# A change to a kernel

A Trainium2 kernel in raw Bass. Each change is traced through the code before it is run; then its result is given, and at the end why.

## The inputs

From the reference program:

~~~python
D_MODEL = 1024
BATCH = 1
SEQ = 512
DEPTH = 1
POOL_WIDTH = D_MODEL // 2
POOL_WINDOWS = (2, 4, 8, 16)
N_POOL_GROUPS = len(POOL_WINDOWS)
POOL_GROUP = POOL_WIDTH // N_POOL_GROUPS
HEAD_DIM = 64
N_HEADS = (D_MODEL // 2) // HEAD_DIM
N_KV = 2
HEADS_PER_KV = N_HEADS // N_KV
Q_WIDTH = N_HEADS * HEAD_DIM
KV_WIDTH = N_KV * HEAD_DIM
CMP_STRIDE = 16
CMP_BLOCK = 2 * CMP_STRIDE
CMP_HIDDEN = 4 * HEAD_DIM
SLC_BLOCK = 64
N_SELECT = 16
WINDOW = 512
Q_BLOCK = SLC_BLOCK
ALIBI_MAX = 8.0
MIX_SIZES = (POOL_WIDTH, Q_WIDTH, KV_WIDTH, KV_WIDTH, KV_WIDTH, KV_WIDTH, KV_WIDTH, KV_WIDTH, 3 * N_HEADS, 2 * D_MODEL)
MIX_IN = sum(MIX_SIZES)
V_SLOTS = (3, 5, 7)
D_FF = 2816
ALPHA = (2.0 * DEPTH) ** 0.25
BETA = (8.0 * DEPTH) ** -0.25
LN_EPS = 1e-5
NEG = -1e30
FORCE = 1e9
kernel_name = 'hybrid_pool_nsa_macaron_block'
~~~

The reference program's inputs, by name, type and shape:

~~~text
x: float32 [1, 512, 1024]
c: float32 [1, 1024]
ln_in_g: float32 [1024]
ln_in_b: float32 [1024]
w_ada: float32 [1, 1024, 9216]
b_ada: float32 [1, 9216]
ffn1_w_in: float32 [1, 1024, 5632]
ffn1_w_out: float32 [1, 2816, 1024]
ln1_g: float32 [1, 1024]
ln1_b: float32 [1, 1024]
w_mix_in: float32 [1, 1024, 3864]
pool_w: float32 [1, 4, 128, 128]
pool_scale: float32 [1, 512]
cmp_pos_k: float32 [1, 32, 64]
cmp_k_w1: float32 [1, 2048, 256]
cmp_k_w2: float32 [1, 256, 64]
cmp_pos_v: float32 [1, 32, 64]
cmp_v_w1: float32 [1, 2048, 256]
cmp_v_w2: float32 [1, 256, 64]
w_branch_a: float32 [1, 512, 1024]
w_branch_b: float32 [1, 512, 1024]
w_mix_out: float32 [1, 1024, 1024]
ln2_g: float32 [1, 1024]
ln2_b: float32 [1, 1024]
ffn2_w_in: float32 [1, 1024, 5632]
ffn2_w_out: float32 [1, 2816, 1024]
ln3_g: float32 [1, 1024]
ln3_b: float32 [1, 1024]
~~~

## The kernel

This version passes the check below. Parts that the changes do not touch are left out, as marked.

~~~python
import math
from contextlib import ExitStack
import numpy as np
import concourse.bass as bass
from concourse import mybir
F32 = mybir.dt.float32
F32R = mybir.dt.float32r
ALU = mybir.AluOpType
ACT = mybir.ActivationFunctionType
AX = mybir.AxisListType
P = 128
D = 1024
T = 512
KT = D // P
# ... lines 15 to 28 left out
ALPHA = 2.0 ** 0.25
# ... lines 30 to 45 left out
C_BADA, C_LNG, C_LNB, C_PSCALE, C_C = 0, 72, 104, 136, 140
N_COLS = 148
# ... lines 48 to 63 left out
ROW_BANK = {1: [7, 5], 2: [7, 1], 3: [7]}
# ... lines 65 to 81 left out
AHEAD = 2
WARM, WARM_SUMS, WARM_AGAIN = 9, 1, 2
X_LOADS = [(0, 2), (2, 4), (4, 6), (6, 7), (7, 8)]
X_LOAD_OF = [0, 0, 1, 1, 2, 2, 3, 4]
SQ_ACT = [2, 4, 6]
SQ_DVE = [m for m in range(KT) if m not in SQ_ACT]
# ... lines 88 to 101 left out
O_SCR = O_ACC + 3 * 4096
O_REGION = O_SCR + 4 * 2048
# ... lines 104 to 110 left out
def part(h):
    return slice(HALF * h, HALF * h + HALF)
# ... lines 113 to 119 left out
def build(nc, xT, cols, ada_w, ada1, ffn_in, ffn_out, mix_w, pool_w, branch_w, mixout_w,
          w1, w2, pos, ident_in, dist_in, cbias_in, cmask_in, icnt_in, out):
    with ExitStack() as ctx:
# ... lines 123 to 125 left out
        X = at("X", [P, KT, T], O_X)
# ... lines 127 to 134 left out
        scr = at("scr", [P, 4, T], O_SCR)
        hh = at("hh", [P, KT, T], O_ADARAW)
        hbuf = at("hbuf", [P, KT, T], O_REGION + 20480)
# ... lines 138 to 141 left out
        R = O_REGION
        cpad = at("cpad", [P, KT, 32], R + 86016)
# ... lines 144 to 182 left out
        colv = at("colv", [P, N_COLS], o + 1536)
        ada = at("ada", [P, 72], o + 2144)
        mod = at("mod", [P, 6, 8], o + 2432)
        cact = at("cact", [P, 8], o + 2624)
# ... lines 187 to 197 left out
        psum = ctx.enter_context(nc.psum_tensor("psum", [P, 8, T], F32))
        def bank(n, w=T):
            return psum[:, n, 0:w]
        def sem(name):
            return ctx.enter_context(nc.semaphore(name))
# ... lines 203 to 205 left out
        x_landed = [sem(f"x_landed{i}") for i in range(len(X_LOADS))]
# ... lines 207 to 211 left out
        cols_landed = sem("cols_landed")
# ... lines 213 to 219 left out
        c_tanh = sem("c_tanh")
# ... lines 221 to 227 left out
        dve_chain = sem("dve_chain")
        act_chain = sem("act_chain")
        s_added = sem("s_added")
        q_added = sem("q_added")
        sq_done = sem("sq_done")
        x_squared = sem("x_squared")
        x_squared_act = sem("x_squared_act")
        h0_made = sem("h0_made")
        h0_hi = sem("h0_hi")
        stats_ready = sem("stats_ready")
        stats_small = sem("stats_small")
        rows_ready = sem("rows_ready")
        rows_copied = sem("rows_copied")
        cpad_made = sem("cpad_made")
        x_summed = sem("x_summed")
        x_sums_taken = sem("x_sums_taken")
        x_stats = sem("x_stats")
        first_rows = sem("first_rows")
        first_rows_taken = sem("first_rows_taken")
# ... lines 247 to 252 stand in the diff
        last_parts = sem("last_parts")
        tokens_act = sem("tokens_act")
        tokens_dve = sem("tokens_dve")
        turned_back = sem("turned_back")
        last_act = sem("last_act")
        last_dve = sem("last_dve")
        first_half_out = sem("first_half_out")
        last_squared = sem("last_squared")
        last_summed = sem("last_summed")
        last_mean = sem("last_mean")
        last_centre = sem("last_centre")
        last_turned = sem("last_turned")
        pool_centred = sem("pool_centred")
        pool_xhat = sem("pool_xhat")
        cmp_turned = sem("cmp_turned")
        cmp_hidden_T = sem("cmp_hidden_T")
        var_done = sem("var_done")
        std_done = sem("std_done")
        mod_ready = sem("mod_ready")
        scaled = sem("scaled")
        xhat_done = sem("xhat_done")
# ... lines 274 to 348 left out
        def _(sp):
# ... lines 350 to 409 left out
            for i, (a, z) in enumerate(X_LOADS):
                sp.dma_start(X[:, a:z, :], xT[:, a:z, :]).then_inc(x_landed[i], 16)
            sp.dma_start(colv[:, :], cols[:, :]).then_inc(cols_landed, 16)
            sp.dma_start(ident[:, :], ident_in[:, :]).then_inc(ident_landed, 16)
            for kind, i in FIRST_LOADS:
                if kind == "half":
                    cols_ = slice(512 * i, 512 * i + 512)
                    sp.dma_start(raw[:, 0, cols_], ffn_in[0, 0, 0, :, cols_]).then_inc(raw_landed[0] if i else half_landed, 16)
# ... lines 418 to 454 left out
                for q in range(2 * (i % 3), 2 * (i % 3) + 2):
                    ada_unit("mix", i // 3, q)
            for m in range(1, KT):
                p = B_MIXOUT + m
                panel(p, mixout_w[m, :, :], slot=p % 2)
            feed_forward(2)
            for i, m in enumerate(range(KT)):
                sp.wait_ge(first_half_out, i + 1)
                sp.dma_start(out[m, :, part(0)], X[:, m, part(0)]).then_inc(out_stored, 16)
            for i in range(KT // 2):
                sp.wait_ge(last_act, i + 1)
                sp.wait_ge(last_dve, i + 1)
                sp.dma_start(out[2 * i:2 * i + 2, :, part(1)].rearrange("m p t -> p m t"),
                             X[:, 2 * i:2 * i + 2, part(1)]).then_inc(out_stored, 16)
            sp.wait_ge(out_stored, 16 * (KT + KT // 2))
        @block.gpsimd
        def _(gp):
            gp.memset(ones[:, :], 1.0).then_inc(memset_done, 1)
# ... lines 473 to 478 stand in the diff
                                 ALU.subtract).then_inc(split_done, 1)
            def half_panel(p, h):
                if h == 0:
                    gp.wait_ge(split_hi, p + 1)
                cols_ = slice(512 * h, 512 * h + 512)
                gp.tensor_tensor(w_lo[:, p % 4, cols_], raw[:, p % 2, cols_], w_hi[:, p % 4, cols_].bitcast(F32),
                                 ALU.subtract).then_inc(split_done if h else half_split, 1)
            def own_split(i):
                p = OWN_FROM + i
                gp.wait_ge(split_hi, p + 1)
                gp.tensor_tensor(late_lo[:, i, :], raw[:, p % 2, :], late_hi[:, i, :].bitcast(F32),
                                 ALU.subtract).then_inc(split_done, 1)
            def splits(start, end):
                head, tail = -(-start // 4), end // 4
                if head >= tail:
                    for p in range(start, end):
                        split(p, p % 4)
                    return
                for p in range(start, 4 * head):
                    split(p, p % 4)
                with gp.Fori(head, tail) as it:
# ... lines 500 to 503 left out
            def whole_h():
                gp.wait_ge(h_low_dve, low_ready(1, 1, 0)[1])
                gp.tensor_tensor(hh[:, 0, :], h_hi[:, 0, :].bitcast(F32), h_lo[:, 0, :].bitcast(F32), ALU.add)
                gp.wait_ge(split_hi, P_GATE + 1)
                gp.tensor_tensor(hh[:, 5, part(0)], h_hi[:, 5, part(0)].bitcast(F32), h_lo[:, 5, part(0)].bitcast(F32),
                                 ALU.add).then_inc(split_done, 1)
            def alibi(j, heads=(0, 1)):
                if j >= 2:
                    gp.wait_ge(shifted, 16 * (j - 1))
                if j == 1:
                    gp.wait_ge(v_turned, 2)
                for hd in heads:
                    gp.tensor_scalar(abias[j % 2][:, hd, :], dist[:, :], 2.0 ** -(HPG * hd + j + 1), None,
                                     ALU.mult).then_inc(bias_made, 1)
            def normalize(u):
                for t in range(TT - 1):
                    gp.wait_ge(scales_made, 3 * u + 1 + t // 2)
                    for hd in range(2):
                        n = 8 * u + 2 * t + hd
                        pr = Pr[:, u % 2, hd, P_OFF[t]:P_OFF[t] + P * (t + 1)]
                        gp.tensor_scalar(pr, pr, pscl[:, n:n + 1], None, ALU.mult).then_inc(probs_pool, 1)
            def low(L, h, m):
                gp.wait_ge(h_hi_done, 8 + 16 * (L - 1) + 8 * h + m + 1)
                gp.tensor_tensor(h_lo[:, m, part(h)], hh[:, m, part(h)], h_hi[:, m, part(h)].bitcast(F32),
                                 ALU.subtract).then_inc(h_low_pool, 1)
            for L, end in ((1, B_MIX), (2, B_FFN2)):
                if L == 1:
                    for h in range(2):
                        gp.wait_ge(split_hi if h else first_hi, 1)
                        cols_ = slice(512 * h, 512 * h + 512)
                        gp.tensor_tensor(w_lo[:, 0, cols_], raw[:, 0, cols_], w_hi[:, 0, cols_].bitcast(F32),
                                         ALU.subtract).then_inc(split_done if h else first_lo, 1)
                    gp.wait_ge(split_done, 1 + SPLITS_DVE)
                    splits(1 + SPLITS_DVE, end + 2)
                    half_panel(end + 2, 0)
                if L == 2:
# ... lines 540 to 542 left out
                    gp.wait_ge(mixc_landed, 16 * 5)
# ... lines 544 to 572 left out
            gp.wait_ge(rows_copied, 3)
            for m in LAST_POOL:
                gp.tensor_tensor(X[:, m, part(0)], X[:, m, part(0)], scr[:, 3, 0:HALF],
                                 ALU.subtract).then_inc(pool_centred, 1)
            gp.wait_ge(rows_copied, 4)
            for i, m in enumerate(LAST_POOL):
                gp.wait_ge(pool_centred, i + 1)
                gp.tensor_tensor(X[:, m, part(0)], X[:, m, part(0)], scr[:, 3, HALF:], ALU.mult).then_inc(pool_xhat, 1)
        @block.tensor
        def _(pe):
            def product(o_, wslot, kk, xh, xl, first, last, w=(w_hi, w_lo)):
                ws = slice(kk * P, (kk + 1) * P)
# ... lines 585 to 599 left out
            def first_modulation_rows(k):
                b = 6 + k % 2
                pe.wait_ge(ada0_landed[k], 16)
                if k == 0:
                    pe.wait_ge(cpad_made, 1)
                if k >= 2:
                    pe.wait_ge(first_mod, k - 1)
                for r in range(KT):
                    q = r % 4
                    ins = pe.matmul(psum[32 * q:32 * q + 32, b, 0:2 * P], cpad[:, r, :],
                                    ada_first[k][:, r, :], start=(r < 4), stop=(r >= 4))
                ins.then_inc(first_rows, 1)
            def first_modulation_cols(k):
                b = 6 + k % 2
                pe.wait_ge(first_rows_taken, k + 1)
                for i in range(2):
                    ins = pe.transpose(psum[:, b, 2 * P + P * i:3 * P + P * i], arow[:, k, P * i:P * i + P],
                                       ident[:, :])
                ins.then_inc(first_cols, 1)
            def first_norm():
                part_of = inv[:, 2:3].broadcast_to([P, 32])
                pe.wait_ge(memset_done, 3)
                for i, (a, z) in enumerate(X_LOADS):
                    pe.wait_ge(x_landed[i], 16)
                    for m in range(a, z):
                        q = 32 * (m % 2)
# ... lines 626 to 637 stand in the diff
                for t in range(TT):
                    pe.wait_ge(x_sums_taken, 1 + t // 2)
                    ins = pe.transpose(psum[:, 1, t * P:(t + 1) * P], sqsum[:, t * P:(t + 1) * P], ident[:, :])
                ins.then_inc(x_stats, 1)
            def first_norm_row(i):
                pe.wait_ge(stats_small, i + 1)
                for t in range(TT):
                    ins = pe.transpose(psum[:, 2 + i, t * P:(t + 1) * P],
                                       st[:, (0, 5)[i], t:t + 1].broadcast_to([P, P]), ident[:, :])
                ins.then_inc(rows_ready, 1)
            def first_half_row(i):
                pe.wait_ge(stats_small if i else last_centre, 7 if i else 1)
                for t in range(2):
                    ins = pe.transpose(psum[:, (5, 7)[i], HALF * i + P * t:HALF * i + P * t + P],
                                       st[:, (7, 6)[i], t:t + 1].broadcast_to([P, P]), ident[:, :])
                ins.then_inc(rows_ready, 1)
            def last_norm():
                def turn(t, m, b, col):
                    return pe.transpose(psum[:, b, col:col + P], X[:, m, t * P:(t + 1) * P], ident[:, :])
                pe.wait_ge(var_done, 2 * 3)
                for i in range(2):
                    for t in (2, 3):
                        ins = pe.transpose(psum[:, SUM_BANK, HALF * i + P * (t - 2):HALF * i + P * (t - 1)],
                                           scr[:, i, t * P:(t + 1) * P], ident[:, :])
# ... lines 662 to 678 left out
                for m in range(KT):
# ... lines 680 to 682 left out
                    if BACK_BANK[m] == ROW_BANK[3][0]:
                        pe.wait_ge(xhat_done, 40 + len(LAST_DVE))
# ... lines 685 to 688 left out
            def turned_sums(L, h):
                late = len(LATE[L])
                for i, added in enumerate((sum_half, q_half)):
                    pe.wait_ge(added, ZH0[L] + late * (h + 1))
                    for t in range(2):
                        to = HALF * i + P * t
                        ins = pe.transpose(psum[:, SUM_BANK, to:to + P], scr[:, i, HALF * h + P * t:HALF * h + P * t + P],
# ... lines 696 to 730 left out
            def feed_forward(n):
                base, cb = in_base(n), chunk_base(n)
                def chunk(it, c2, b, taken=None):
                    c = 2 * it + c2
                    need(pe, hidden_made, cb + c - 1 if taken is None else taken)
                    for gu in range(2):
                        panel_over_h(base + 2 * c + gu, 2 * c2 + gu, b + gu)
                if n == 1:
                    for i in range(FIRST * KT):
                        k, m = divmod(i, FIRST)
                        if i == 0:
                            pe.wait_ge(first_lo, 1)
                            pe.wait_ge(h_hi_done, 1)
                            for b in range(2):
                                ws = slice(b * P, b * P + P)
                                pe.matmul(bank(b), w_hi[:, 0, ws], h_hi[:, 0, :], start=True, stop=False)
                                pe.matmul(bank(b), w_lo[:, 0, ws], h_hi[:, 0, :], start=False, stop=False)
                            pe.wait_ge(h_split, 1)
                            for b in range(2):
                                pe.matmul(bank(b), w_hi[:, 0, b * P:b * P + P], h_lo[:, 0, :], start=False, stop=False)
                        if i < 2:
# ... lines 752 to 763 stand in the diff
                        if i % 8 == 7:
                            ins.then_inc(panels_used, 1)
                    chunk(1, 1, 6, 0)
                    chunk(2, 0, 0, cb + 1)
                    chunk(2, 1, 2, cb + 2)
                else:
                    group(2)
                    pe.wait_ge(xhat_done, 40)
                    for k in range(KT):
                        if k % 4 == 0:
                            pe.wait_ge(split_done, base + GROUP + k // 4 + 1)
                        for gu in range(2):
                            ins = product(bank(gu), k // 4, 2 * (k % 4) + gu, h_hi[:, k, :], h_lo[:, k, :],
                                          k == 0, k == KT - 1)
                        if k % 4 == 3:
                            ins.then_inc(panels_used, 1)
                    chunk(1, 1, 6, 0)
# ... lines 781 to 817 left out
                            if h == 1 and kk == kn - 1:
                                ins.then_inc(panels_used, 1)
                            elif k == FT - 1:
                                ins.then_inc(half_made, 1)
                            if h == 1 and n == 1:
                                beside(1, 0, k)
                            elif h == 1 and k == LAST_SUMS_AT:
                                turned_sums(3, 0)
                            elif h == 1 and k in (LAST_MEAN_AT, LAST_ROWS_AT):
                                first_half_row(int(k == LAST_ROWS_AT))
                            k += 1
                if n == 2:
                    last_norm()
            pe.wait_ge(memset_done, 1)
            def busy(n, b=7):
                for i in range(n):
                    pe.matmul(psum[:, b, 0:P], ones[:, :], ones[:, :], start=True, stop=True)
            busy(WARM)
# ... lines 836 to 843 stand in the diff
            first_modulation_rows(1)
            busy(WARM_AGAIN, 1)
            feed_forward(1)
            pidx = {name: B_MIX + i for i, name in enumerate(MIX)}
            def k8_panel(name):
                n = MIX8.index(name)
                if name in ("q1", "q2"):
                    pe.wait_ge(kv_blocks, 4 if name == "q1" else 8)
                elif n > KT:
                    pe.wait_ge(act_evac, n - 3)
                elif name == "u3":
                    pe.wait_ge(xhat_done, 24)
                p = pidx[name]
                panel_over_h(p, p % 4, MIX_BANK[name])
            def gate_columns():
                pe.wait_ge(split_done, P_GATE + 1)
                for k in range(KT):
                    q = 32 * (k % 4)
# ... lines 862 to 887 left out
            for kt in range(HID_T):
                ins = pe.transpose(psum[:, 3, P * kt:P * kt + P], scr[:, 0, P * kt:P * kt + P], ident[:, :])
# ... lines 890 to 914 left out
            def score(u, t):
# ... lines 916 to 934 left out
                for hd in range(2):
                    rows = slice(64 * hd, 64 * hd + 64)
# ... lines 937 to 986 left out
            def weigh(u):
                j, br = PAIR_UNITS[u]
                r = 32 * j
                halves = (slice(0, 64), slice(64, 128))
# ... lines 991 to 1088 left out
        def _(act):
            chain = [0]
            def link(ins):
                chain[0] += 1
                ins.then_inc(act_chain, 1)
                act.wait_ge(act_chain, chain[0])
# ... lines 1095 to 1119 left out
            def square(L, m):
# ... lines 1121 to 1123 left out
                to = scr[:, 2 + m % 2, :]
                if L == 2:
                    to = bank(SQ_BANK + m % 2) if m else scr[:, 1, :]
                act.activation(to, X[:, m, :], ACT.Square).then_inc(sq_done, 1)
# ... lines 1128 to 1131 left out
            def norm():
# ... lines 1133 to 1136 left out
                def first_split(h):
                    act.wait_ge(raw_landed[0] if h else half_landed, 16)
                    cols_ = slice(512 * h, 512 * h + 512)
                    act.activation(w_hi[:, 0, cols_], raw[:, 0, cols_], ACT.Copy).then_inc(split_hi if h else first_hi, 1)
                first_split(0)
                def make_h(m):
                    act.wait_ge(xhat_done, m)
                    act.wait_ge(first_mod, m + 1)
                    act.activation(hbuf[:, m, :], X[:, m, :], ACT.Identity,
                                   bias=mod[:, 1, m:m + 1], scale=mod[:, 0, m:m + 1]).then_inc(h_made, 1)
                def make_hi(m):
                    act.wait_ge(h_made, m)
                    act.activation(h_hi[:, m, :], hbuf[:, m, :], ACT.Copy).then_inc(h_hi_done, 1)
                act.wait_ge(scaled, 1)
                act.activation(scr[:, 2, :], bank(2), ACT.Copy).then_inc(rows_copied, 1)
                act.wait_ge(first_scale, 1)
                link(act.activation(mod[:, 5, 0:1], psum[:, 6, 1:2], ACT.Identity, bias=mod[:, 1, 0:1],
                                    scale=colv[:, C_LNB:C_LNB + 1]))
                act.activation(mod[:, 1, 0:1], psum[:, 6, 0:1], ACT.Identity,
                               bias=mod[:, 5, 0:1]).then_inc(first_mod, 1)
                act.wait_ge(first_mod, 1)
                for h in range(2):
                    act.wait_ge(h0_made, h + 1)
                    act.activation(h_hi[:, 0, part(h)], psum[:, 4 + h, part(h)], ACT.Identity,
                                   bias=mod[:, 1, 0:1]).then_inc(h_hi_done if h else h0_hi, 1)
                act.activation(scr[:, 3, :], bank(3), ACT.Copy).then_inc(rows_copied, 1)
# ... lines 1163 to 1165 left out
                for m in range(KT):
# ... lines 1167 to 1172 left out
                    if m + AHEAD < KT:
                        first_row(m + AHEAD)
                act.wait_ge(mod_ready, 1)
                for m in range(KT):
                    scale_x(0, m)
            def scale_x(L, m):
                act.wait_ge(xhat_done, (8, 24, 40)[L])
                act.activation(X[:, m, :], X[:, m, :], ACT.Identity,
                               bias=mod[:, 3, m:m + 1], scale=mod[:, 2, m:m + 1]).then_inc(x_scaled, 1)
            def square_half(L, i, h):
# ... lines 1183 to 1187 left out
                to = psum[:, ROW_BANK[L][h], 0:HALF] if m == KT - 1 else scr[:, 2 + m % 2, part(h)]
                act.activation(to, X[:, m, part(h)], ACT.Square).then_inc(sq_half, 1)
            def norm_halves(L):
# ... lines 1191 to 1196 left out
                def make_first(h):
                    act.wait_ge(xhat_done, 8 + 16 * (L - 1) + 8 * h + 1)
                    act.activation(h_hi[:, 0, part(h)], X[:, 0, part(h)], ACT.Identity,
                                   bias=mod[:, 1, 0:1], scale=mod[:, 0, 0:1]).then_inc(h_hi_done, 1)
                def make(h, m):
                    act.wait_ge(xhat_done, 8 + 16 * (L - 1) + 8 * h + m + 1)
                    to = psum[:, LOW_BANK[L], 0:HALF] if m in LOW_DVE[h] else hh[:, m, part(h)]
                    act.activation(to, X[:, m, part(h)], ACT.Identity,
                                   bias=mod[:, 1, m:m + 1], scale=mod[:, 0, m:m + 1]).then_inc(h_made, 1)
# ... lines 1206 to 1216 left out
                act.wait_ge(mod_ready, L + 1)
# ... lines 1218 to 1247 left out
            def last_norm():
                b0 = ROW_BANK[3][0]
                def first_half(m):
                    if m in LAST_POOL:
                        act.wait_ge(pool_xhat, LAST_POOL.index(m) + 1)
                    else:
                        act.wait_ge(xhat_done, 40 + LAST_DVE.index(m) + 1)
                    act.activation(X[:, m, part(0)], X[:, m, part(0)], ACT.Identity,
                                   bias=mod[:, 3, m:m + 1], scale=mod[:, 2, m:m + 1]).then_inc(first_half_out, 1)
                square_half(3, 0, 0)
                act.wait_ge(var_done, 2 * 3)
                act.activation(psum[:, b0, 10:12], psum[:, b0, 8:10], ACT.Sqrt).then_inc(std_done, 1)
                for i in range(2):
                    act.wait_ge(rows_ready, 2 * 3 + 1 + i)
                    act.activation(scr[:, 3, part(i)], psum[:, (5, 7)[i], part(i)], ACT.Copy).then_inc(rows_copied, 1)
                act.wait_ge(mod_ready, 4)
# ... lines 1264 to 1266 left out
                for t in (2, 3):
                    act.activation(scr[:, 2, P * (t - 2):P * (t - 1)], psum[:, 5, P * (t - 2):P * (t - 1)], ACT.Square,
# ... lines 1269 to 1279 left out
                def second_half(m):
                    act.wait_ge(turned_back, m + 1)
                    act.activation(X[:, m, part(1)], psum[:, BACK_BANK[m], 0:HALF], ACT.Identity,
                                   bias=mod[:, 3, m:m + 1], scale=mod[:, 2, m:m + 1]).then_inc(last_act, 1)
# ... lines 1284 to 1290 left out
            def feed_forward(n):
                base, cb = in_base(n), chunk_base(n)
                def chunk(it, c2, b=None):
                    c = 2 * it + c2
                    if not (isinstance(c, int) and c == 0):
                        act.wait_ge(hidden_made, cb + c)
                        act.activation(act_hi[:, c - 1, :] if isinstance(c, int) else
                                       act_hi[:, bass.ds(c - 1, 1), :].rearrange("p o t -> p (o t)"),
                                       scr[:, 1 - c2, :], ACT.Copy).then_inc(act_hi_done, 1)
# ... lines 1300 to 1303 left out
                    act.activation(scr[:, c2, :], bank(2 * c2 if b is None else b), ACT.Tanh,
# ... lines 1305 to 1317 left out
                    chunk(0, 0, 2)
                    split_before(base + 5)
                    chunk(0, 1, 4)
                    split_before(base + 6)
                    act.wait_ge(panels_used, base + 6)
                    chunk(1, 0, 0)
                p = base + 9
                split(p, p % 4, loads_of(p))
                act.wait_ge(panels_used, base + 7)
                chunk(1, 1, 6)
                split(p + 1, (p + 1) % 4, loads_of(p + 1))
                with act.Fori(2, FT // 2) as it:
                    chunk(it, 0)
                    chunk(it, 1)
                todo[0] = base + IN_PANELS + 3
                act.wait_ge(hidden_made, cb + FT)
                act.activation(act_hi[:, FT - 1, :], scr[:, (FT - 1) % 2, :], ACT.Copy).then_inc(act_hi_done, 1)
            act.preload_act_table(ACT.Tanh)
# ... lines 1336 to 1341 stand in the diff
            norm()
            feed_forward(1)
            act.preload_act_table(ACT.Sqrt)
            for m in range(LATE[1][0]):
                split_before(B_FFN1 + IN_PANELS + 3 * m + 3)
                square(1, m)
            split_before(B_MIX - 2)
            norm_halves(1)
            def taken(name):
                return B_MIX + MIX.index(name) + 1
            def take_u(g):
                act.activation(pads[:, g % 2, 16:528], bank(2 + g), ACT.Copy).then_inc(act_evac, 1)
            def pool_high(g):
                act.wait_ge(pool_delta, g + 2)
                act.activation(pool_hi[:, g, :], pads[:, 2 + g % 2, 16:528], ACT.Copy).then_inc(pool_hi_done, 1)
            def take_q(j):
                wait_used(taken(f"q{j}"))
                act.activation(qT[:, j, :], bank(MIX_BANK[f"q{j}"]), ACT.Copy, scale=HEAD ** -0.5).then_inc(act_evac, 1)
# ... lines 1360 to 1377 left out
            sq = scr[:, 1, 0:256]
            act.activation(sq, hb, ACT.Square).then_inc(cmp_sq, 1)
# ... lines 1380 to 1421 left out
            for g in range(4):
                act.wait_ge(pool_mixed, g + 1) if g < 3 else act.wait_ge(panels_used, taken("poolw"))
                act.activation(pool_hi[:, g, :], bank(4 + g), ACT.Copy,
                               scale=colv[:, C_PSCALE + g:C_PSCALE + g + 1]).then_inc(poolout_hi, 1)
# ... lines 1426 to 1475 left out
        def _(dve):
            chain = [0]
            def link(ins):
                chain[0] += 1
                ins.then_inc(dve_chain, 1)
                dve.wait_ge(dve_chain, chain[0])
            summed = [0]
            def sums(L, m):
# ... lines 1484 to 1489 left out
                total = bank(SUMS_BANK) if L == 2 else scr[:, 0, :]
                a = X[:, 0, :] if m == 1 else total
                to = scr[:, 0, :] if m == LATE[L][0] - 1 else total
                dve.tensor_tensor(to, a, X[:, m, :], ALU.add).then_inc(s_added, 1)
            def squares(L, m):
# ... lines 1495 to 1497 left out
                if L == 2:
                    dve.tensor_tensor(scr[:, 1, :], bank(SQ_BANK + m % 2), scr[:, 1, :], ALU.add).then_inc(q_added, 1)
                    return
                a = scr[:, 2, :] if m == 1 else scr[:, 1, :]
                dve.tensor_tensor(scr[:, 1, :], a, scr[:, 2 + m % 2, :], ALU.add).then_inc(q_added, 1)
# ... lines 1503 to 1511 left out
            def modulation(b, chunk, chunks):
                for q in range(4):
                    at_ = slice(32 * q, 32 * q + 32)
                    cols_ = slice(8 * chunk, 8 * (chunk + chunks))
                    ins = dve.tensor_tensor(ada[at_, cols_], psum[at_, b, q:32 * chunks:4],
                                            colv[at_, C_BADA + cols_.start:C_BADA + cols_.stop], ALU.add)
                ins.then_inc(ada_taken, 1)
            def norm_columns(L):
                g = colv[:, C_LNG + 8 * L:C_LNG + 8 * L + 8]
                b = colv[:, C_LNB + 8 * L:C_LNB + 8 * L + 8]
                if L < 3:
                    sh = ada[:, 24 * L:24 * L + 8]
                    sc = ada[:, 24 * L + 8:24 * L + 16]
                    link(dve.tensor_scalar(mod[:, 5, :], sc, 1.0, None, ALU.add))
                    dve.scalar_tensor_tensor(mod[:, 0, :], mod[:, 5, :], -0.5, g, ALU.mult, ALU.mult)
                    link(dve.tensor_tensor(mod[:, 1, :], mod[:, 5, :], b, ALU.mult))
                    dve.tensor_scalar(mod[:, 2, :], g, -0.5 * ALPHA, None, ALU.mult)
                    dve.tensor_scalar(mod[:, 3, :], b, ALPHA, None, ALU.mult)
                    dve.tensor_tensor(mod[:, 1, :], mod[:, 1, :], sh, ALU.add).then_inc(mod_ready, 1)
                else:
                    dve.tensor_scalar(mod[:, 2, :], g, -0.5, None, ALU.mult)
                    dve.tensor_scalar(mod[:, 3, :], b, 1.0, None, ALU.mult).then_inc(mod_ready, 1)
# ... lines 1534 to 1550 left out
            def late_part(L, i):
# ... lines 1552 to 1555 left out
                total = bank(SUMS_BANK) if L == 2 else scr[:, 0, :]
                dve.tensor_tensor(total, total, X[:, m, :], ALU.add).then_inc(s_added, 1)
            def late_tile(L, i, h):
# ... lines 1559 to 1566 left out
                dve.scalar_tensor_tensor(X[:, m, part(h)], psum[:, late_bank(L, i, h), part(h)], mod[:, 4, m:m + 1],
                                         X[:, m, part(h)], ALU.mult, ALU.add).then_inc(z_half, 1)
            def late_sum(L, i, h):
# ... lines 1570 to 1572 left out
                if L == 3:
                    dve.wait_ge(z_half, ZH0[L] + h + 1)
                    dve.tensor_tensor(scr[:, 0, part(h)], scr[:, 0, part(h)], X[:, m, part(h)],
                                      ALU.add).then_inc(sum_half, 1)
                    return
                dve.scalar_tensor_tensor(scr[:, 0, part(h)], psum[:, late_bank(L, i, h), part(h)], mod[:, 4, m:m + 1],
                                         scr[:, 0, part(h)], ALU.mult, ALU.add).then_inc(sum_half, 1)
            def late_square(L, i, h):
# ... lines 1581 to 1587 left out
                src = psum[:, ROW_BANK[L][h], 0:HALF] if m == KT - 1 else scr[:, 2 + m % 2, part(h)]
                dve.tensor_tensor(scr[:, 1, part(h)], src, scr[:, 1, part(h)], ALU.add).then_inc(q_half, 1)
            def variance(L, h):
                ts = slice(2 * h, 2 * h + 2)
# ... lines 1592 to 1606 left out
            def factor(L, h):
                ts = slice(2 * h, 2 * h + 2)
# ... lines 1609 to 1615 left out
            def normalize(L, h, m):
# ... lines 1617 to 1619 left out
                dve.tensor_tensor(X[:, m, part(h)], X[:, m, part(h)], psum[:, b, 0:HALF], ALU.subtract).then_inc(scaled, 1)
                dve.wait_ge(scaled, n)
                dve.tensor_tensor(X[:, m, part(h)], X[:, m, part(h)], psum[:, b, HALF:], ALU.mult).then_inc(xhat_done, 1)
            def first_h(L, h):
                dve.wait_ge(mod_ready, L + 1)
                dve.wait_ge(xhat_done, 8 + 16 * (L - 1) + 8 * h + 1)
                link(dve.tensor_scalar(psum[:, LOW_BANK[L] if h else SUM_BANK, 0:HALF], X[:, 0, part(h)],
                                       mod[:, 0, 0:1], mod[:, 1, 0:1], ALU.mult, ALU.add))
# ... lines 1628 to 1679 left out
            def last_norm():
# ... lines 1681 to 1685 left out
                dve.wait_ge(rows_copied, 3)
                for m in LAST_DVE:
                    dve.tensor_tensor(X[:, m, part(0)], X[:, m, part(0)], psum[:, 5, part(0)],
                                      ALU.subtract).then_inc(scaled, 1)
                dve.wait_ge(rows_copied, 4)
                for i, m in enumerate(LAST_DVE):
                    dve.wait_ge(scaled, 40 + i + 1)
                    dve.tensor_tensor(X[:, m, part(0)], X[:, m, part(0)], psum[:, 7, part(1)],
                                      ALU.mult).then_inc(xhat_done, 1)
                late_tile(3, 0, 1)
                ts = slice(2, 4)
# ... lines 1697 to 1730 left out
                def second_half(m):
                    dve.wait_ge(turned_back, m + 1)
                    dve.tensor_scalar(X[:, m, part(1)], psum[:, BACK_BANK[m], 0:HALF], mod[:, 2, m:m + 1],
                                      mod[:, 3, m:m + 1], ALU.mult, ALU.add).then_inc(last_dve, 1)
# ... lines 1735 to 1740 left out
            def ada_unit(phase, step, q):
# ... lines 1742 to 1744 left out
                if isinstance(step, int):
                    sc = cact[:, step:step + 1]
                else:
                    sc = cact[:, bass.ds(step, 1)]
# ... lines 1749 to 1753 left out
            def feed_forward(n):
                base, cb = in_base(n), chunk_base(n)
                def lo(c, b):
# ... lines 1757 to 1762 left out
                    dve.tensor_tensor(lo_, scr[:, b, :], hi.bitcast(F32), ALU.subtract).then_inc(act_split, 1)
                def chunk(it, c2, with_ada, b=None):
# ... lines 1765 to 1768 left out
                    b0 = 2 * c2 if b is None else b
                    dve.scalar_tensor_tensor(scr[:, c2, :], scr[:, c2, :], 1.0, bank(b0),
# ... lines 1771 to 1779 left out
                    dve.tensor_tensor(scr[:, c2, :], scr[:, c2, :], bank(b0 + 1), ALU.mult).then_inc(hidden_made, 1)
# ... lines 1781 to 1806 left out
            def residual(L, gate_chunk, factor, used):
# ... lines 1808 to 1810 left out
                for m in range(tiles):
                    if m >= 2:
                        squares(L, m - 1)
                    if m == 0:
                        dve.wait_ge(ada_cols, L)
                        modulation(mod_bank, gate_chunk, chunks)
                        dve.wait_ge(ada_taken, L)
                        link(dve.tensor_scalar(mod[:, 4, :], ada[:, 8 * gate_chunk:8 * gate_chunk + 8], factor,
                                               None, ALU.mult))
                    if m == 3:
                        dve.wait_ge(x_scaled, 8 * L)
                        norm_columns(L)
                    dve.wait_ge(panels_used, used(m))
                    dve.wait_ge(x_scaled, 8 * (L - 1) + m + 1)
                    dve.scalar_tensor_tensor(X[:, m, :], bank(y_bank + m % 2), mod[:, 4, m:m + 1], X[:, m, :],
                                             ALU.mult, ALU.add).then_inc(z_done, 1)
                    sums(L, m)
                    if L < 3 and 1 <= m <= len(LATE[L]):
                        late_part(L, m - 1)
                squares(L, tiles - 1)
# ... lines 1831 to 1844 stand in the diff
                                          ALU.mult, ALU.add))
# ... lines 1846 to 1853 stand in the diff
                link(dve.tensor_reduce(pair, psum[:, 6 + k % 2, 2 * P:].rearrange("p (i q c) -> p i q c", i=2, c=32)
                                       [:, :, :, 0], AX.X, ALU.add))
                shift_, scale_ = pair[:, 0:1], pair[:, 1:2]
                if k == 0:
                    dve.scalar_tensor_tensor(mod[:, 0, 0:1], scale_, first_b[:, 0:1], mod[:, 4, 0:1],
                                             ALU.add, ALU.mult).then_inc(first_scale, 1)
                    return
                link(dve.scalar_tensor_tensor(mod[:, 5, k:k + 1], scale_, first_b[:, k:k + 1], b0[:, k:k + 1],
                                              ALU.add, ALU.mult))
                dve.scalar_tensor_tensor(mod[:, 0, k:k + 1], scale_, first_b[:, k:k + 1], mod[:, 4, k:k + 1],
                                         ALU.add, ALU.mult)
                dve.scalar_tensor_tensor(mod[:, 1, k:k + 1], shift_, colv[:, C_BADA + k:C_BADA + k + 1],
                                         mod[:, 5, k:k + 1], ALU.add, ALU.add).then_inc(first_mod, 1)
            def first_low(L, k):
                dve.wait_ge(h_hi_done, 8 * L + k + 1)
                dve.tensor_tensor(h_lo[:, k, :], hbuf[:, k, :], h_hi[:, k, :].bitcast(F32),
                                  ALU.subtract).then_inc(h_split, 1)
            def first_tile(m):
                if m == 0:
# ... lines 1873 to 1879 stand in the diff
                    dve.wait_ge(rows_ready, 2)
                    dve.wait_ge(scaled, 1)
                    dve.wait_ge(first_scale, 1)
                    for h in range(2):
                        dve.scalar_tensor_tensor(psum[:, 4 + h, part(h)], X[:, 0, part(h)], mod[:, 0, 0:1],
                                                 psum[:, 3, part(h)], ALU.mult, ALU.mult).then_inc(h0_made, 1)
                    for h in range(2):
                        dve.wait_ge(h_hi_done if h else h0_hi, 1)
                        ins = dve.scalar_tensor_tensor(h_lo[:, 0, part(h)], psum[:, 4 + h, part(h)], mod[:, 1, 0:1],
                                                       h_hi[:, 0, part(h)].bitcast(F32), ALU.add, ALU.subtract)
                    ins.then_inc(h_split, 1)
                else:
# ... lines 1892 to 1898 stand in the diff
                dve.tensor_tensor(w_lo[:, p % 4, :], raw[:, p % 2, :], w_hi[:, p % 4, :].bitcast(F32),
                                  ALU.subtract).then_inc(split_done, 1)
            first_norm()
            first_tile(0)
            first_tile(1)
            for m in range(1, KT):
                first_columns(m)
                if m + 1 < KT:
                    first_tile(m + 1)
                else:
                    first_xhat(0)
# ... lines 1910 to 1915 stand in the diff
            norm_halves(1)
            def taken(name):
                return B_MIX + MIX.index(name) + 1
            dve.wait_ge(h_low_pool, low_ready(1, 1, 7)[1])
            for i in range(4):
                ins = dve.memset(pads[:, i, 0:16], 0.0)
            ins.then_inc(pool_delta, 1)
            dve.memset(Pc[:, :, :, N_CMP:CPAD], 0.0)
            dve.memset(blocks[:, 4 * 512:], 0.0)
            dve.wait_ge(const_landed, 16 * 3)
            for kv, name in enumerate(("kc", "vc")):
                dve.wait_ge(panels_used, B_MIX + GROUP)
                for half in range(2):
                    for r in range(2):
                        for g in range(GROUPS):
                            src = psum[64 * g:64 * g + 64, kv, r:T:2].rearrange("p (n i) -> p i n", i=8)
                            dst = blocks[64 * r:64 * r + 64, 0:4 * 512].rearrange("p (n i c) -> p n i c", n=4, c=64)\
                                [:, 2 * kv + half, :, 32 * g:32 * g + 32]
# ... lines 1934 to 1938 left out
            for g, w in enumerate(WINDOWS):
# ... lines 1940 to 1946 left out
                cur, oth = s, scr[:, 2:4, :].rearrange("p a t -> p (a t)")
# ... lines 1948 to 1965 left out
            sq = scr[:, 1, 0:256]
# ... lines 1967 to 1971 left out
            dve.scalar_tensor_tensor(scr[:, 0, 0:256], sq, 1.0, hb, ALU.add, ALU.mult).then_inc(cmp_act, 1)
# ... lines 1973 to 1976 left out
            for g in range(GROUPS):
                rows = slice(64 * g, 64 * g + 64)
# ... lines 1979 to 2015 left out
            def scales(u, part):
                j, br = PAIR_UNITS[u]
                ts = (slice(0, 2), slice(2, 3), slice(3, 4))[part]
                cs = slice(8 * u + 2 * ts.start, 8 * u + 2 * ts.stop)
# ... lines 2020 to 2057 left out
            for g in range(4):
                dve.wait_ge(poolout_hi, g + 1)
                dve.scalar_tensor_tensor(pool_lo[:, g, :], bank(4 + g), colv[:, C_PSCALE + g:C_PSCALE + g + 1],
# ... lines 2061 to 2132 left out
def _mixer_columns():
    q0, kv0, g0 = 512, 1024, 1792
    br0 = g0 + 24
# ... lines 2136 to 2140 left out
    at["gate"] = np.concatenate([np.arange(24) + g0, np.full(P - 24, -1)])
# ... lines 2142 to 2179 left out
    ins = {}
    for name in arrays:
        arrays[name] = np.ascontiguousarray(arrays[name])
        ins[name] = nc.dram_tensor(f"in_{name}", arrays[name].shape, F32, kind="ExternalInput").ap()
# ... lines 2184 to 2189 left out
~~~

## The check

Each version is built for the chip and then run in the instruction-level simulator with its race detector on. The run must end, and the outputs must be finite and agree with the reference within bounds. A version can fail by a data race, a semaphore race, a deadlock, NaN or inf, wrong values, a read of memory that it has not written, or a refusal by the build. The simulator fills memory that was never written with NaN and refuses most reads of bytes that still belong to an earlier tile.

## Change 1, to the kernel above

~~~diff
--- before.py
+++ after.py
@@ -247,6 +247,7 @@
         first_cols = sem("first_cols")
         first_mod = sem("first_mod")
         first_scale = sem("first_scale")
+        cact_made = sem("cact_made")
         last_columns = sem("last_columns")
         tokens_turned = sem("tokens_turned")
         shift_made = sem("shift_made")
@@ -473,6 +474,13 @@
             gp.memset(cpad[:, :, :], 0.0).then_inc(memset_done, 1)
             gp.memset(inv[:, 0:2], 0.5 / D)
             gp.memset(inv[:, 2:4], 1.0 / D).then_inc(memset_done, 1)
+            gp.wait_ge(c_tanh, 1)
+            gp.tensor_scalar(cact[:, :], cact[:, :], 0.5, 0.5, ALU.mult, ALU.add).then_inc(cact_made, 1)
+            gp.wait_ge(cact_made, 1)
+            gp.wait_ge(memset_done, 2)
+            gp.tensor_tensor(cact[:, :], cact[:, :], colv[:, C_C:C_C + 8], ALU.mult).then_inc(cact_made, 1)
+            gp.wait_ge(cact_made, 2)
+            gp.tensor_copy(cpad[:, :, 0:1], cact[:, :].rearrange("p (r o) -> p r o", o=1)).then_inc(cpad_made, 1)
             def split(p, slot):
                 gp.wait_ge(split_hi, p + 1)
                 gp.tensor_tensor(w_lo[:, slot, :], raw[:, slot % 2, :], w_hi[:, slot, :].bitcast(F32),
@@ -626,12 +634,19 @@
                         pe.matmul(psum[q:q + 32, 0, :], part_of, X[:, m, :], start=(m < 2), stop=(m >= KT - 2))
                     for m in range(a, z):
                         q = 32 * (m % 2)
+                        if m == KT - 1:
+                            pe.wait_ge(x_squared, len(SQ_DVE))
+                            pe.wait_ge(x_squared_act, len(SQ_ACT) + 1)
+                            for h in range(2):
+                                ins = pe.matmul(psum[64 + 32 * h:96 + 32 * h, 0, part(h)], part_of, hbuf[:, m, part(h)],
+                                                start=False, stop=True)
+                            continue
                         if m in SQ_ACT:
                             pe.wait_ge(x_squared_act, SQ_ACT.index(m) + 1)
                         else:
                             pe.wait_ge(x_squared, SQ_DVE.index(m) + 1)
-                        ins = pe.matmul(psum[64 + q:96 + q, 0, :], part_of, hbuf[:, m, :],
-                                        start=(m < 2), stop=(m >= KT - 2))
+                        pe.matmul(psum[64 + q:96 + q, 0, :], part_of, hbuf[:, m, :],
+                                  start=(m < 2), stop=False)
                 ins.then_inc(x_summed, 1)
             def first_norm_columns():
                 pe.wait_ge(ident_landed, 16)
@@ -752,12 +767,14 @@
                             continue
                         if m == (0 if k else 2) and k + 1 < KT:
                             first_modulation_cols(k + 1)
-                        if m == (0 if k else 4) and k + AHEAD < KT:
+                        if m == (2 if k else 5) and k + AHEAD < KT:
                             first_modulation_rows(k + AHEAD)
                         if m == 0:
                             pe.wait_ge(h_split, k + 1)
-                        if i in (2, 3):
-                            pe.wait_ge(rows_copied, i - 1)
+                        if i == 2:
+                            pe.wait_ge(scaled, 2)
+                        if i == 3:
+                            pe.wait_ge(xhat_done, 1)
                         if i == 4 or i % 8 == 0:
                             pe.wait_ge(split_done, base + i // 8 + 1)
                         ins = product(bank(m), (i // 8) % 4, i % 8, h_hi[:, k, :], h_lo[:, k, :], k == 0, k == KT - 1)
@@ -836,8 +853,8 @@
             first_norm()
             busy(WARM_SUMS)
             first_norm_columns()
+            first_norm_row(0)
             first_modulation_rows(0)
-            first_norm_row(0)
             first_modulation_cols(0)
             first_norm_row(1)
             busy(2, 1)
@@ -1336,6 +1353,8 @@
             for m in SQ_ACT:
                 act.wait_ge(x_landed[X_LOAD_OF[m]], 16)
                 act.activation(hbuf[:, m, :], X[:, m, :], ACT.Square).then_inc(x_squared_act, 1)
+            act.wait_ge(x_landed[X_LOAD_OF[KT - 1]], 16)
+            act.activation(hbuf[:, KT - 1, part(1)], X[:, KT - 1, part(1)], ACT.Square).then_inc(x_squared_act, 1)
             act.wait_ge(cols_landed, 16)
             act.activation(cact[:, :], colv[:, C_C:C_C + 8], ACT.Tanh, scale=0.5).then_inc(c_tanh, 1)
             act.preload_act_table(ACT.Sqrt)
@@ -1831,14 +1850,11 @@
             g0, b0 = colv[:, C_LNG:C_LNG + 8], colv[:, C_LNB:C_LNB + 8]
             def x_square(m):
                 dve.wait_ge(x_landed[X_LOAD_OF[m]], 16)
-                dve.tensor_tensor(hbuf[:, m, :], X[:, m, :], X[:, m, :], ALU.mult).then_inc(x_squared, 1)
+                cols_ = part(0) if m == KT - 1 else slice(0, T)
+                dve.tensor_tensor(hbuf[:, m, cols_], X[:, m, cols_], X[:, m, cols_], ALU.mult).then_inc(x_squared, 1)
             for m in SQ_DVE:
                 x_square(m)
-            dve.wait_ge(c_tanh, 1)
-            link(dve.scalar_tensor_tensor(cact[:, :], cact[:, :], 1.0, colv[:, C_C:C_C + 8], ALU.add, ALU.mult))
-            link(dve.tensor_scalar(cact[:, :], cact[:, :], 0.5, None, ALU.mult))
-            dve.wait_ge(memset_done, 2)
-            dve.tensor_copy(cpad[:, :, 0:1], cact[:, :].rearrange("p (r o) -> p r o", o=1)).then_inc(cpad_made, 1)
+            dve.wait_ge(cols_landed, 16)
             link(dve.tensor_scalar(first_b[:, :], colv[:, C_BADA + 8:C_BADA + 16], 1.0, None, ALU.add))
             dve.tensor_scalar(mod[:, 4, :], g0, -0.5, None, ALU.mult)
             link(dve.scalar_tensor_tensor(mod[:, 1, 0:1], first_b[:, 0:1], b0[:, 0:1], colv[:, C_BADA:C_BADA + 1],
@@ -1846,8 +1862,6 @@
             dve.wait_ge(x_summed, 1)
             for h in range(2):
                 dve.tensor_copy(sqsum[:, part(h)], psum[:, 0, part(h)]).then_inc(x_sums_taken, 1)
-            dve.tensor_scalar(mod[:, 2, :], g0, -0.5 * ALPHA, None, ALU.mult)
-            dve.tensor_scalar(mod[:, 3, :], b0, ALPHA, None, ALU.mult).then_inc(mod_ready, 1)
             def first_columns(k):
                 dve.wait_ge(first_cols, k + 1)
                 pair = psum[:, 6 + k % 2, 0:2]
@@ -1873,7 +1887,7 @@
                     dve.wait_ge(rows_ready, 1)
                 else:
                     dve.wait_ge(rows_copied, 2)
-                dve.tensor_tensor(X[:, m, :], X[:, m, :], scr[:, 2, :] if m else bank(2),
+                dve.tensor_tensor(X[:, m, :], X[:, m, :], scr[:, 2, :] if m > 1 else bank(2),
                                   ALU.subtract).then_inc(scaled, 1)
                 if m == 0:
                     first_columns(0)
@@ -1892,7 +1906,8 @@
                     first_xhat(m)
             def first_xhat(m):
                 dve.wait_ge(scaled, m + 1)
-                dve.tensor_tensor(X[:, m, :], X[:, m, :], scr[:, 3, :], ALU.mult).then_inc(xhat_done, 1)
+                dve.tensor_tensor(X[:, m, :], X[:, m, :], bank(3) if m == 1 else scr[:, 3, :],
+                                  ALU.mult).then_inc(xhat_done, 1)
             def first_panel_low(p):
                 dve.wait_ge(split_done, p)
                 dve.wait_ge(split_hi, p + 1)
@@ -1910,6 +1925,9 @@
                 first_low(0, m)
                 for p in FIRST_SPLITS[m - 1]:
                     first_panel_low(p)
+            dve.tensor_scalar(mod[:, 2, :], g0, -0.5 * ALPHA, None, ALU.mult)
+            dve.tensor_scalar(mod[:, 3, :], b0, ALPHA, None, ALU.mult).then_inc(mod_ready, 1)
+            dve.wait_ge(cact_made, 2)
             feed_forward(1)
             ob1 = B_FFN1 + IN_PANELS
             residual(1, 2, 0.25, lambda m: ob1 + 3 * m + 3)
~~~

### Trace

1. Hunks in order.
 - A new semaphore `cact_made`.
 - gp builds `cact` and `cpad`, formerly on dve.
 - PE's sum of squares for m=7 splits into halves in bank 0, quadrants 64 and 96.
 - `first_modulation_rows` moves from m 4/0 to 5/2. The waits at i=2 and i=3 become `scaled` 2 and `xhat_done` 1.
 - `first_norm_row(0)` moves ahead of `first_modulation_rows(0)`.
 - ACT squares the second half of X tile 7, and dve squares only the first half.
 - dve drops the `cact` work and waits `cols_landed`.
 - The writes of `mod[:, 2]` and `mod[:, 3]` move after the tile loop.
 - `first_tile(1)` reads banks 2 and 3 directly.
 - dve waits `cact_made` 2 before `feed_forward(1)`.

2. gp chain. ACT writes tanh(c/2) into `cact` after `cols_landed`, then raises `c_tanh`. gp waits for it, so both `cact` and `colv` are written and ordered. 0.5·tanh+0.5, then times c, equals the old (tanh+1)·c·0.5. Waits on `cact_made` 1 and 2 separate the dependent gp instructions, matching the Trainium skill's GPSIMD page, which asks for a semaphore wait there rather than trusting program order. All operands are fp32 in SBUF, and `cpad[:, :, 0:1]` and the rearranged `cact` are both [128, 8, 1].

3. Is the `cpad` memset complete before its column is overwritten? `memset_done` goes 1 (ones), 2 (cpad), 3 (inv), all from gp, and gp waits 2. PE uses `cpad` after `cpad_made` 1. The later reader `ada_unit` on dve indexes `cact`. The printed call sequence reaches `feed_forward(1)` only after `dve.wait_ge(cact_made, 2)`, and `first_columns` does not read `cact`. This closes.

4. Could gp block others? ACT's tanh needs only X loads and `cols_landed`. gp's next duty waits `first_hi`, which ACT raises later in `norm()`. There is no cycle.

5. Squares. `SQ_DVE` = [0,1,3,5,7], length 5; ACT makes 3+1 = 4 increments. PE at m=7 waits `x_squared` 5 and `x_squared_act` 4, so both halves of `hbuf[:, 7]` exist. Quadrant 64 holds m=0,2,4,6 and quadrant 96 holds 1,3,5. The half h=0 adds to quadrant 64, columns 0-255; h=1 adds to quadrant 96, columns 256-511. Their starts were m=0 and m=1 over all 512 columns, so the written bits are set and both additions accumulate. Each column receives tile 7 exactly once across the two quadrants, provided the quadrants are later added. The earlier even/odd split across them already requires that addition.

6. Columns 256-511 of quadrant 64 and 0-255 of quadrant 96 never see `stop=True`. Does that spoil the read? The Trainium skill's PSUM page says `last_mm` has no observable effect on hardware and that hardware allows a synchronised read of a partial sum; that speaks of the chip, not of the simulator. `ins` is the h=1 matmul after `continue`, and it carries `x_summed`; matmuls complete in order, so dve's copy is ordered.

7. ACT's new read of X tile 7 against dve's in-place subtract: PE waited `x_squared_act` 4 before `x_summed`, and dve waited `x_summed`. Closed. ACT's `make_h(7)` overwrites `hbuf[:, 7]` only after `xhat_done`, later still.

8. dve set-up. `first_b` and `mod[:, 4]` read `colv`; the new `cols_landed` wait replaces what `c_tanh` gave. Each `link` counts itself, so two removed links shift nothing. `mod_ready` 1 now comes after the loop. The printed ACT reader waits `mod_ready` 1 after its own loop, then runs `scale_x`. That loop's printed needs are `xhat_done` and `first_mod`, so no cycle appears.

9. `first_norm_row(0)` earlier: it needs `stats_small` 1 and `ident`. dve's `first_tile(0)` takes `rows_ready` 1 before asking for `first_cols` 1, so dve cannot have needed the modulation first. Bank 2 has no printed earlier user.

10. `first_tile(1)`: dve waits `rows_copied` 2, so ACT's copies out of banks 2 and 3 are finished before dve reads them. Its subtract raises `scaled` to 2. `first_xhat(1)` reads bank 3 and is the first to raise `xhat_done`, because `first_xhat(0)` is last. PE overwrites bank 2 at i=2 after `scaled` 2 and bank 3 at i=3 after `xhat_done` 1. dve's tile-0 reads of bank 3 precede through `h0_made`, ACT and `rows_copied` 2. Each instruction has one PSUM tensor input. Closed.

11. Can PE at i=2 starve dve? dve needs `rows_copied` 2, which ACT reaches after `h0_made` 2, already implied by `h_split` 1. `first_modulation_cols(1)` is issued before that wait at m=2, so `first_columns(1)` is fed. No cycle.

12. Moved `first_modulation_rows`. The use of m=5 suggests FIRST = 6. At k=0, rows(2) now follows the i=4 wait on `split_done`. That needs gp's second half, hence ACT's `first_split(1)`, and ACT's loop at m=0 blocks in `first_row(2)`. The `first_split(1)` call lies in the unprinted lines around 1163-1172, so its place before `first_row(2)` is not shown. At k=1, rows(3) is at i=8, after `h_split` 2. It waits `first_mod` 2, and cols(3) follows at k=2, m=0, so the row feed keeps one step ahead. At k=4, rows(6) now follows the i=24 wait for panel 3. The last trip with rows is k=5, rows(7), before cols(7) at k=6.

13. Bank 7 or 6 is rewritten only after `first_mod` k-1, when dve has used it. The printed order satisfies this.

14. The riskiest new access is dve's direct read of banks 2 and 3 against PE's product. `scaled` 2 and `xhat_done` 1 close it. The remaining doubt is a deadlock through the unprinted order of ACT's splits in step 12; nothing printed shows a cycle. The forecast is that the version runs and agrees with the reference.

Verdict before the run: it passes the check (chance of passing: 77 in 100).

### Result

The version passed the check. It also gave the right result on a Trainium2 chip.

## Why change 1 passed

A near version failed with a data race:

~~~text
RaceCondition: Single-core race (core 0)
READ(colv_111) without proper synchronization with prior op WRITE(colv_111) that updates cols_landed to 16, but this READ only waited on cols_landed >= 0. The prior op is SDMA packets on HWDGE queue of SP (qSPDynamicHW) engines 0,1,2,3,4,5,6,7,8,9,10,11,12,13,14,15 (#5 on engine 0).
Prior Instruction I-133 :  SP DMACopy out=[dt.float32@colv_111_set:[[148, 128], [1, 148]]] in=[dt.float32@in_cols_set:[[148, 128], [1, 148]]] queue=qSPDynamicHW mode=Copy oob_is_err=True cce_op=AluOpType.bypass single_packet=False ant_dge_precooked=True  update:S[cols_landed]+=16
[cut]
~~~

From that version to this one (the hunks that bear on the fault; 4 others are left out):

~~~diff
--- before.py
+++ after.py
@@ -1847,4 +1855,5 @@
             for m in SQ_DVE:
                 x_square(m)
+            dve.wait_ge(cols_landed, 16)
             link(dve.tensor_scalar(first_b[:, :], colv[:, C_BADA + 8:C_BADA + 16], 1.0, None, ALU.add))
             dve.tensor_scalar(mod[:, 4, :], g0, -0.5, None, ALU.mult)
@@ -1854,11 +1863,4 @@
             for h in range(2):
                 dve.tensor_copy(sqsum[:, part(h)], psum[:, 0, part(h)]).then_inc(x_sums_taken, 1)
-            dve.wait_ge(c_tanh, 1)
-            link(dve.scalar_tensor_tensor(cact[:, :], cact[:, :], 1.0, colv[:, C_C:C_C + 8], ALU.add, ALU.mult))
-            link(dve.tensor_scalar(cact[:, :], cact[:, :], 0.5, None, ALU.mult))
-            dve.wait_ge(memset_done, 2)
-            dve.tensor_copy(cpad[:, :, 0:1], cact[:, :].rearrange("p (r o) -> p r o", o=1)).then_inc(cpad_made, 1)
-            dve.tensor_scalar(mod[:, 2, :], g0, -0.5 * ALPHA, None, ALU.mult)
-            dve.tensor_scalar(mod[:, 3, :], b0, ALPHA, None, ALU.mult).then_inc(mod_ready, 1)
             def first_columns(k):
                 dve.wait_ge(first_cols, k + 1)
~~~

The easiest break is the `colv` read that follows dve's squares. In the kernel before the change, `dve.wait_ge(c_tanh, 1)` stood ahead of `first_b`. ACT raises `c_tanh` only after `act.wait_ge(cols_landed, 16)`, so that wait also ordered dve's `colv` reads behind the DMA. Moving the `cact` work to gp takes it away. What remains ahead of `first_b` is the waits of `x_square` on `x_landed`, and the `colv` DMA is issued after the X loads, so they prove nothing about it. The version replaces the lost order with `dve.wait_ge(cols_landed, 16)`.

The near version had no such line. Its `dve.wait_ge(c_tanh, 1)` stood only after the `sqsum` copies, behind the `first_b` and `mod[:, 4, :]` reads of `colv`. The message names the DMA into `colv_111`, `cols_landed` to 16, and a READ that "only waited on cols_landed >= 0". The reading instruction is cut; it is likely `first_b`, the first `colv` read in that place.

The deciding rule is from the message and from the DMA page: data counts as landed once the full increment of 16 has been waited for, directly or through another engine's semaphore. gp's own `colv` read keeps its order through `gp.wait_ge(c_tanh, 1)`.

The trace in hindsight. The forecast was right. Step 8 decided it: "the new `cols_landed` wait replaces what `c_tanh` gave" is the line the near version lacked, though step 14 named the bank 2 and 3 reads as riskiest instead. No conclusion proved false, but step 2 overstates the page it cites: that page asks for the wait when a Pool instruction reads partitions that a different core wrote, and here every operand covers the same 128 partitions, so the `cact_made` waits are not that case.

Step 12 rested on "suggests FIRST = 6" and on the place of `first_split(1)` and the contents of `first_row`, which are not printed. Its numbers follow from that guess: `rows(3)` at i = 8, `rows(6)` at i = 26 after the i = 24 wait. The run settles its deadlock doubt for this version, and the reported chip result agrees. Step 13's cycle through banks 6 and 7 also ran clean, with the taker of `first_rows_taken` unprinted.

To carry over. When work moves to another engine and its wait goes with it, list every later read on the old engine that relied on that wait, including reads of a DMA's destination that it ordered only through a third engine.
